# Moving the first two head pairs onto the DMA-transposed fp16 weight path, with early value-range scales, new home placement and a relocated gate reduction

A Trainium2 kernel in Tile, reviewed for correctness before it was run.

## The reference

~~~python
import jax, jax.numpy as jnp
from jax import lax
import numpy as np
D_MODEL = 1024
BATCH = 1
SEQ = 1024
DEPTH = 1
CHUNK = 64
Q_BLOCK = 128
HEAD_DIM = 64
FOX_HEADS = 8
SB_HEADS = 8
FOX_WIDTH = FOX_HEADS * HEAD_DIM
SB_WIDTH = SB_HEADS * HEAD_DIM
MIX_WIDTH = FOX_WIDTH + SB_WIDTH
IN_SPLITS = (FOX_WIDTH, FOX_WIDTH, FOX_WIDTH, FOX_WIDTH, FOX_HEADS,
             SB_WIDTH, SB_WIDTH, SB_WIDTH, SB_WIDTH)
IN_WIDTH = 4 * FOX_WIDTH + FOX_HEADS + 4 * SB_WIDTH
DEEPNORM_ALPHA = (2.0 * DEPTH) ** 0.25
DEEPNORM_BETA = (8.0 * DEPTH) ** -0.25
LN_EPS = 1e-5
kernel_name = "hybrid_fox_stickbreaking_deepnorm_adaln"
def _layer_norm(x, gain=None, bias=None):
    xf = x.astype(jnp.float32)
    mu = jnp.mean(xf, axis=-1, keepdims=True)
    var = jnp.mean(jnp.square(xf - mu), axis=-1, keepdims=True)
    y = (xf - mu) * lax.rsqrt(var + LN_EPS)
    if gain is not None:
        y = y * gain.astype(jnp.float32) + bias.astype(jnp.float32)
    return y
def _split_columns(h):
    outs, off = [], 0
    for w in IN_SPLITS:
        outs.append(h[..., off:off + w])
        off += w
    return outs
def _to_heads(t, n_heads):
    b, s, _ = t.shape
    return t.reshape(b, s, n_heads, HEAD_DIM).transpose(0, 2, 1, 3)
def _from_heads(t):
    b, h, s, d = t.shape
    return t.transpose(0, 2, 1, 3).reshape(b, s, h * d)
def _fox_block(q, k, v, f_q, f_k, q_pos, k_pos):
    scale = HEAD_DIM ** -0.5
    s = jnp.einsum('bhqd,bhkd->bhqk', q, k).astype(jnp.float32) * scale
    s = s + (f_q[..., :, None] - f_k[..., None, :])
    causal = k_pos[None, :] <= q_pos[:, None]
    s = jnp.where(causal, s, -jnp.inf)
    p = jax.nn.softmax(s, axis=-1)
    return jnp.einsum('bhqk,bhkd->bhqd', p.astype(v.dtype), v)
def _stick_breaking_block(q, k, v, q_pos, k_pos):
    scale = HEAD_DIM ** -0.5
    z = jnp.einsum('bhqd,bhkd->bhqk', q, k).astype(jnp.float32) * scale
    strict = k_pos[None, :] < q_pos[:, None]
    log_beta = jax.nn.log_sigmoid(z)
    log_keep = jnp.where(strict, jax.nn.log_sigmoid(-z), 0.0)
    later = lax.cumsum(log_keep, axis=3, reverse=True) - log_keep
    w = jnp.where(strict, jnp.exp(log_beta + later), 0.0)
    return jnp.einsum('bhqk,bhkd->bhqd', w.astype(v.dtype), v)
def setup_inputs(seed: int = 0) -> dict:
    key = jax.random.key(seed)
    ks = jax.random.split(key, 16)
    x = jax.random.normal(ks[0], (BATCH, SEQ, D_MODEL), jnp.float32)
    c = jax.random.normal(ks[1], (BATCH, D_MODEL), jnp.float32)
    w_ada = jax.random.normal(ks[2], (DEPTH, D_MODEL, 3 * D_MODEL), jnp.float32) * (0.5 * D_MODEL ** -0.5)
    b_ada = 0.02 * jax.random.normal(ks[3], (DEPTH, 3 * D_MODEL), jnp.float32)
    col_scale = []
    for idx, w in enumerate(IN_SPLITS):
        is_value = idx in (2, 6)
        col_scale.append(jnp.full((w,), DEEPNORM_BETA if is_value else 1.0, jnp.float32))
    col_scale = jnp.concatenate(col_scale)
    w_in = jax.random.normal(ks[4], (DEPTH, D_MODEL, IN_WIDTH), jnp.float32) * (D_MODEL ** -0.5) * col_scale
    b_f = 2.0 + 0.5 * jax.random.normal(ks[5], (DEPTH, FOX_HEADS), jnp.float32)
    w_out = jax.random.normal(ks[6], (DEPTH, MIX_WIDTH, D_MODEL), jnp.float32) * (MIX_WIDTH ** -0.5) * DEEPNORM_BETA
    ln_g = 1.0 + 0.02 * jax.random.normal(ks[7], (DEPTH, D_MODEL), jnp.float32)
    ln_b = 0.02 * jax.random.normal(ks[8], (DEPTH, D_MODEL), jnp.float32)
    return {"x": x, "c": c, "w_ada": w_ada, "b_ada": b_ada, "w_in": w_in, "b_f": b_f,
            "w_out": w_out, "ln_g": ln_g, "ln_b": ln_b}
def reference(x, c, w_ada, b_ada, w_in, b_f, w_out, ln_g, ln_b):
    dtype = x.dtype
    seq = x.shape[1]
    n_blocks = seq // Q_BLOCK
    pos = jnp.arange(seq, dtype=jnp.int32)
    for layer in range(DEPTH):
        mod = jax.nn.silu(c) @ w_ada[layer] + b_ada[layer]
        shift = mod[:, :D_MODEL]
        scale = mod[:, D_MODEL:2 * D_MODEL]
        gate = mod[:, 2 * D_MODEL:]
        u = (_layer_norm(x) * (1.0 + scale[:, None, :].astype(jnp.float32))
             + shift[:, None, :].astype(jnp.float32)).astype(dtype)
        h = u @ w_in[layer]
        fq, fk, fv, fg, ff, sq, sk, sv, sg = _split_columns(h)
        log_f = jax.nn.log_sigmoid(ff.astype(jnp.float32) + b_f[layer].astype(jnp.float32))
        f_cum = jnp.cumsum(log_f, axis=1).transpose(0, 2, 1)
        fq, fk, fv = _to_heads(fq, FOX_HEADS), _to_heads(fk, FOX_HEADS), _to_heads(fv, FOX_HEADS)
        sq, sk, sv = _to_heads(sq, SB_HEADS), _to_heads(sk, SB_HEADS), _to_heads(sv, SB_HEADS)
        fox_out, sb_out = [], []
        for i in range(n_blocks):
            qs, ke = i * Q_BLOCK, (i + 1) * Q_BLOCK
            q_pos, k_pos = pos[qs:ke], pos[:ke]
            fox_out.append(_fox_block(fq[:, :, qs:ke], fk[:, :, :ke], fv[:, :, :ke],
                                      f_cum[:, :, qs:ke], f_cum[:, :, :ke], q_pos, k_pos))
            sb_out.append(_stick_breaking_block(sq[:, :, qs:ke], sk[:, :, :ke], sv[:, :, :ke],
                                                q_pos, k_pos))
        y_fox = _from_heads(jnp.concatenate(fox_out, axis=2)) * jax.nn.silu(fg)
        y_sb = _from_heads(jnp.concatenate(sb_out, axis=2)) * jax.nn.silu(sg)
        y = jnp.concatenate([y_fox, y_sb], axis=-1) @ w_out[layer]
        resid = DEEPNORM_ALPHA * x.astype(jnp.float32) + gate[:, None, :].astype(jnp.float32) * y.astype(jnp.float32)
        x = _layer_norm(resid, ln_g[layer], ln_b[layer]).astype(dtype)
    return x
_drawn_inputs = setup_inputs
def setup_inputs(seed=0):
    import zlib
    import numpy as np
    out = dict(_drawn_inputs(seed))
    spreads = {}
    factors = {'b_ada': 8.0, 'b_f': 64.0, 'ln_g': 8.19, 'ln_b': 8.56}
    for name, (base, spread) in spreads.items():
        noise = np.random.default_rng([zlib.crc32(name.encode()), seed]).standard_normal(out[name].shape)
        drawn = base * np.exp(spread * noise) if base else spread * noise
        out[name] = __import__('jax').numpy.asarray(drawn.astype(out[name].dtype))
    for name, factor in factors.items():
        out[name] = (out[name] * factor).astype(out[name].dtype)
    return out
~~~

## The kernel before

This version passed the check below.

Parts that the change does not touch are left out, as marked.

~~~python
from contextlib import ExitStack
import concourse.bass as bass
import concourse.tile as tile
from concourse import mybir
from concourse.masks import make_identity
from concourse._compat import with_exitstack
F32 = mybir.dt.float32
F32R = mybir.dt.float32r
F16 = mybir.dt.float16
BF16 = mybir.dt.bfloat16
AF = mybir.ActivationFunctionType
ALU = mybir.AluOpType
P = 128
SEQ = 1024
D = 1024
NB = 8
NPAIR = 8
HD = 64
EPS = 1e-5
ALPHA = 2.0 ** 0.25
SCALE = HD ** -0.5
MASKED = -1.0e30
BIG = 3.0e38
UP = 2.0 ** 15
FIRST_CROSSED = 2
@with_exitstack
def tile_hybrid_layer(
    ctx: ExitStack,
    tc: tile.TileContext,
    x: bass.AP,
    c_t: bass.AP,
    b_ss: bass.AP,
    b_gate: bass.AP,
    w_ss: bass.AP,
    w_gate: bass.AP,
# ... lines 36 to 43 left out
):
    nc = tc.nc
    cp = ctx.enter_context(tc.tile_pool(name="const", bufs=1))
    sb = ctx.enter_context(tc.tile_pool(name="sb", bufs=1))
    ps = ctx.enter_context(tc.tile_pool(name="ps", bufs=1, space=bass.MemoryType.PSUM))
    dr = ctx.enter_context(tc.tile_pool(name="dr", bufs=1, space=bass.MemoryType.DRAM))
    def big(tag, bufs, name, dt=F32, shape=None):
        return sb.tile(shape or [P, 1024], dt, tag=tag, bufs=bufs, name=name)
    def att_tile(name, dt=F32):
        return big("att", 6, name, dt)
    def pt_tile(name, dt=F32R, shape=None):
        return big("pt", 3, name, dt, shape or [P, 2, 1024])
    def acc_tile(name):
        return ps.tile([P, 512], F32, tag="acc", bufs=2, name=name)
    def pv_tile(name, which=0):
        return ps.tile([P, 512], F32, tag=f"pv{which}", bufs=1, name=name)
    s_turn, pools = [0], []
    def free_pool(name):
        while pools:
            pools.pop().close()
        pools.append(ExitStack())
        return pools[0].enter_context(tc.tile_pool(name=name, bufs=1, space=bass.MemoryType.PSUM))
    two_banks = [free_pool("ps_t")]
    ctx.callback(lambda: [p_.close() for p_ in pools])
    def t_tile(name):
        return two_banks[0].tile([P, 512], F32, tag="T", bufs=2, name=name)
    def s_tile(name, one_of=1):
        if one_of == 2 and not s_turn[0]:
            two_banks[0] = free_pool("ps_s")
        s_turn[0] += one_of - 1
        return (two_banks[0] if s_turn[0] % 2 else ps).tile([P, 2, 512], F32, tag="S", bufs=1, name=name)
    RING = 5
    WARM = (4, 1, 1, 1, 1)
    NORM_ON = {6: nc.vector, 7: nc.vector}
    FGATE = 7
    FLOG = 8
    FROW = 16
    GATE = 20
    NORM_SPACE = 5
    NORM_AT = 18
    def after(*instructions):
        stack = ExitStack()
        for i in instructions:
            stack.enter_context(tc.issue_after(i.ins))
        return stack
    ident = cp.tile([P, P], F32, tag="ident", name="ident")
    make_identity(nc, ident)
    causal = cp.tile([P, P], F32, tag="causal", name="causal")
    nc.gpsimd.memset(causal, 0.0)
    nc.gpsimd.affine_select(out=causal, in_=causal, pattern=[[-1, P]], base=0,
                            channel_multiplier=1, compare_op=ALU.is_ge, fill=MASKED)
    ones = cp.tile([P, 1], F32, tag="ones", name="ones")
    nc.gpsimd.memset(ones, 1.0)
    half = cp.tile([P, 1], F32R, tag="half", name="half")
    nc.gpsimd.memset(half.bitcast(F32), 0.5)
    qz = [[cp.tile([P, P], F32R, tag=f"qz{h}{b}", name=f"qz{h}{b}") for b in range(2)] for h in range(2)]
    for h in range(2):
        for t in qz[h]:
            nc.gpsimd.memset(t.bitcast(F32), 0.0)
    gate = cp.tile([P, D], F32, tag="gate", name="gate")
    mhalf = cp.tile([P, 1], F32, tag="mhalf", name="mhalf")
    nc.gpsimd.memset(mhalf, -0.5)
    y_dr = dr.tile([NPAIR, P, SEQ], F32, tag="y_dr", name="y_dr")
    f_dr = dr.tile([8, SEQ], F32, tag="f_dr", name="f_dr")
    def raw_tile(name):
        return sb.tile([P, 528], F32, tag="wraw", bufs=2, name=name)
    def ring_w(key):
        return [sb.tile([P, 528], F32R, tag=tag, bufs=RING, name=f"{tag}_{key}") for tag in ("whi", "wlo")]
    def fetch_w(key, src, n, scale=None, home=None):
        raw = raw_tile(f"raw_{key}")[:, :n]
        nc.sync.dma_start(raw, src)
        if scale is not None:
            nc.gpsimd.tensor_tensor(raw, raw, scale, op=ALU.mult)
        hi, lo = home or ring_w(key)
        nc.gpsimd.tensor_scalar(hi[:, :n], raw, 1.0, 1.0, op0=ALU.mult, op1=ALU.mult)
        nc.gpsimd.tensor_tensor(lo[:, :n], raw, hi.bitcast(F32)[:, :n], op=ALU.subtract)
        return hi, lo
    def fetch_half(p, m, h):
# ... lines 122 to 124 left out
    E = mybir.EngineType
# ... lines 126 to 129 left out
    c_sb = cp.tile([P, NB], F32, tag="c_sb", name="c_sb")
# ... lines 131 to 137 left out
    def load_ss(kb):
        t = sb.tile([P, 2, D], F32, tag="v", bufs=3, name=f"wss_{kb}")
# ... lines 140 to 144 left out
    bss_sb = cp.tile([P, NB, 2], F32, tag="bss", name="bss_sb")
# ... lines 146 to 150 left out
    cm = cp.tile([P, NB], F32, tag="cm", name="cm")
    sc = cp.tile([P, NB], F32, tag="sc", name="sc")
# ... lines 153 to 165 left out
    def ln_finish(st, name):
        mv = sb.tile([P, 2], F32, tag="mv", bufs=3, name=f"mv_{name}")
        aggr[0] = nc.vector.bn_aggr(mv, st)
        rs = sb.tile([P, 2], F32, tag="rs", bufs=3, name=f"rs_{name}")
# ... lines 170 to 172 left out
    def ln_stats(src, name, behind):
        st = sb.tile([P, 3, 6], F32, tag="st", bufs=3, name=f"st_{name}")[:, :2, :]
# ... lines 175 to 180 left out
    modc = cp.tile([P, NB, 2], F32, tag="modc", name="modc")
# ... lines 182 to 213 left out
    xT = {}
    def u_turn(kb, a=0, b=512, tp=None, tiles=None):
        tp = xT[kb, a] = tp or t_tile(f"xT_{kb}_{a}")
        for t in tiles or range(a // P, b // P):
# ... lines 218 to 254 left out
    def evac_g(p, ch, acc, sg):
        s = slice(ch * 512, ch * 512 + 512)
        first = nc.scalar.activation(sg[:, s], acc, AF.Tanh, scale=0.5)
        nc.vector.scalar_tensor_tensor(sg[:, s], sg[:, s], 1.0, acc, op0=ALU.add, op1=ALU.mult)
        return first
    def m_step(acc, tiles, kt, ch):
        hi, lo = tiles[kt // 4]
        c = slice((kt % 4) * P, (kt % 4) * P + P)
        s = slice(ch * 512, ch * 512 + 512)
        nc.tensor.matmul(acc, hi[:, c], u_hi[kt][:, s], start=(kt == 0), stop=False)
        nc.tensor.matmul(acc, hi[:, c], u_lo[kt][:, s], start=False, stop=False)
        nc.tensor.matmul(acc, lo[:, c], u_hi[kt][:, s], start=False, stop=(kt == NB - 1))
    qst, kst, klo, sgt, vt = {}, {}, {}, {}, {}
    key_casts = []
# ... lines 269 to 275 left out
    def evac_m(p, m, ch, acc, heads=(0, 1)):
# ... lines 277 to 280 left out
        else:
            return evac_g(p, ch, acc, sgt[p])
    def gen_m(p, m):
        tiles = fetch_m(p, m)
        yield
# ... lines 286 to 293 left out
                yield
    fsb = cp.tile([P, 8, NB], F32, tag="fsb", name="fsb")
    flf = cp.tile([P, 1 + 8 * NB], F32, tag="flf", name="flf")
    nc.gpsimd.memset(flf[:, 0:1], 0.0)
    later = cp.tile([P, 8, NB], F32, tag="later", name="later")
    nc.gpsimd.memset(later, 1.0)
    nc.gpsimd.memset(later[:, :, 0:1], 0.0)
    v_evacs = []
    v_up, v_down, v_two = {}, {}, {}
    def gen_ranges():
        for _ in range(NORM_AT):
            yield
        nc.gpsimd.tensor_copy(modc[:, 1, :], bss_sb[:, 1, :])
        m2 = rng[:, 0:2]
        nc.vector.tensor_reduce(out=m2, in_=modc.rearrange("p k i -> p i k"), op=ALU.max,
                                axis=mybir.AxisListType.X, apply_absolute_value=True)
        nc.vector.tensor_tensor(rng[:, 2:3], m2[:, 0:1], m2[:, 1:2], op=ALU.add)
        fr = modc.rearrange("p k i -> p (k i)")[:, :12]
        for g in range(1, 4):
            n = 528 if g == 1 else 512
            for h in range(4):
                raw = raw_tile(f"n{g}_{h}")[:, :n]
                nc.sync.dma_start(raw, w_vf[h] if g == 1 else w_v[g - 1, h])
                at = 4 * g - 4 + h
                nc.vector.tensor_tensor_reduce(out=raw, in0=raw, in1=raw, op0=ALU.mult, op1=ALU.add, scale=1.0,
                                               scalar=0.0, accum_out=fr[:, at:at + 1])
                for _ in range(NORM_SPACE):
                    yield
        row = t_tile("u_row")[0:1, :P]
        nc.tensor.transpose(row, rng[:, 2:3], ident)
        nc.vector.tensor_reduce(out=rng[0:1, 3:4], in_=row, op=ALU.max, axis=mybir.AxisListType.X)
        yield
        yield
        yield
        yield
        ps_r = t_tile("ranges")
        nc.tensor.matmul(ps_r[:, 0:1], ones[0:1, :].to_broadcast([1, P]), rng[0:1, 3:4], start=True, stop=True)
        nc.tensor.matmul(ps_r[:, 4:16], ones.to_broadcast([P, P]), fr, start=True, stop=True)
        top = rng[:, 4:5]
        nc.vector.tensor_scalar(top, ps_r[:, 0:1], 1.0e-30, None, op0=ALU.max)
        nc.vector.reciprocal(top, top)
        up, down = rng[:, 5:8], rng[:, 8:11]
        nc.vector.tensor_reduce(out=up, in_=ps_r[:, 4:16].rearrange("p (g h) -> p g h", h=4), op=ALU.add,
                                axis=mybir.AxisListType.X)
        nc.vector.tensor_scalar(up, up, 1.0e-30, None, op0=ALU.max)
        nc.gpsimd.tensor_tensor(up, up, mhalf.to_broadcast([P, 3]), op=ALU.pow)
        nc.gpsimd.tensor_scalar(up, up, top, 900.0, op0=ALU.mult, op1=ALU.mult)
        nc.vector.reciprocal(down, up)
        nc.vector.tensor_scalar(down, down, 1.0 / UP, None, op0=ALU.mult)
        for g in range(1, 4):
            v_up[g], v_down[g] = up[:, g - 1:g], down[:, g - 1:g]
    rng = bss_sb.rearrange("p k i -> p (k i)")
    def make_v(g):
        if 2 * g >= FIRST_CROSSED:
            v_two[g] = sb.tile([P, 2, NB, 256], F16, tag="v", bufs=3, name=f"v_g{g}")
            for i in range(2):
                vt[2 * g + i] = v_two[g][:, i]
            return
        for p in (2 * g, 2 * g + 1):
            vt[p] = sb.tile([P, NB, 256], F32R, tag="v", bufs=3, name=f"v_{p}")
    def v_tile(g, t, acc, quarters):
        n = 264 if g == 1 else 256
        ts_ = slice(t * P, (t + 1) * P)
        for kt in range(NB):
            hi, lo = quarters[kt // 2]
            s = slice((kt % 2) * n, (kt % 2) * n + n)
            nc.tensor.matmul(acc[:, :n], u_hi[kt][:, ts_], hi[:, s], start=(kt == 0), stop=False)
            nc.tensor.matmul(acc[:, :n], u_lo[kt][:, ts_], hi[:, s], start=False, stop=False)
            nc.tensor.matmul(acc[:, :n], u_hi[kt][:, ts_], lo[:, s], start=False, stop=(kt == NB - 1))
            if kt in (1, 3, 5):
                yield
        if g in v_two:
            v5 = v_two[g][:, :, t].rearrange("p i (x c) -> p i x c", c=HD)
            a5 = acc[:, :256].rearrange("p (i x c) -> p i x c", i=2, c=HD)
            up = v_up[g][:, 0:1]
            nc.scalar.activation(v5[:, :, 0::3, :], a5, AF.Copy, scale=up)
            for i in range(2):
                nc.vector.scalar_tensor_tensor(v5[:, i, 1:3, :], a5[:, i], up, v5[:, i, 0::3, :],
                                               op0=ALU.mult, op1=ALU.subtract)
        for i in range(0 if g in v_two else 2):
            v4 = vt[2 * g + i].rearrange("p t (x c) -> p t x c", c=HD)
            a4 = acc[:, i * P:(i + 1) * P].rearrange("p (x c) -> p x c", c=HD)
            v_evacs.append(nc.scalar.copy(v4[:, t, 0::3, :], a4))
            v_evacs.append(nc.vector.tensor_tensor(v4[:, t, 1:3, :], a4, v4.bitcast(F32)[:, t, 0::3, :],
                                                   op=ALU.subtract))
        if g == 1:
            nc.vector.tensor_tensor(fsb[:, :, t], acc[:, 256:264], bf_sb, op=ALU.add)
        yield
    def gen_v(g, quarters=None, tiles=range(NB)):
        n = 264 if g == 1 else 256
        if quarters is None:
            quarters = []
            for h in range(4):
                src = w_vf[h] if g == 1 else w_v[g - (g > 1), h]
                quarters.append(fetch_w(f"v{g}_{h}", src, 2 * n))
        yield
        yield
# ... lines 391 to 394 left out
    def gen_forget():
        ff = fsb.rearrange("p h t -> p (h t)")
        ab = cp.tile([P, 64], F32, tag="fab", name="fab")
        lf = flf[:, 1:]
        nc.vector.scalar_tensor_tensor(ab, ff, -1.0, ff, op0=ALU.mult, op1=ALU.max)
        for _ in range(FGATE):
            yield
        with after(*gates):
            nc.scalar.activation(ab, ab, AF.Sigmoid)
            logs = nc.scalar.activation(ab, ab, AF.Ln)
        with after(logs):
            nc.scalar.activation(cm, c_sb, AF.Sigmoid)
        for _ in range(FLOG):
            yield
        with after(*lows[-1:]):
            nc.vector.scalar_tensor_tensor(lf, ff, 0.0, ab, op0=ALU.min, op1=ALU.add)
        pre = ff
        nc.vector.tensor_tensor_scan(pre, flf[:, 0:64], later.rearrange("p h t -> p (h t)"), initial=0.0,
                                     op0=ALU.add, op1=ALU.mult)
        for _ in range(FROW - 8):
            yield
        scratch = att_tile("fscratch")
        tri, fr = scratch[:, :P], scratch[:64, P:2 * P]
        nc.gpsimd.memset(tri, 1.0)
        nc.gpsimd.affine_select(out=tri, in_=tri, pattern=[[1, P]], base=0,
                                channel_multiplier=-1, compare_op=ALU.is_ge, fill=0.0)
        for _ in range(8):
            yield
        f_ps = s_tile("f_ps", 2)
        fp = f_ps[:, 0, :64]
        nc.tensor.matmul(fp, tri, lf, start=True, stop=False)
        nc.tensor.matmul(fp, ones.to_broadcast([P, P]), pre, start=False, stop=True)
        fc = cp.tile([P, 64], F32, tag="fab", name="fc")
        nc.scalar.activation(fc, fp, AF.Copy, scale=-1.0)
        yield
        yield
        ft = f_ps[:64, 1, :P]
        nc.tensor.transpose(ft, fc, ident)
        nc.scalar.copy(fr, ft)
        nc.sync.dma_start(f_dr.rearrange("h (t p) -> (h t) p", p=P), fr)
        yield
    fb = {}
    def load_fb(hh):
        fb[hh] = att_tile(f"fb_{hh}")
        nc.scalar.dma_start(fb[hh], f_dr[hh:hh + 1, :].to_broadcast([P, SEQ]))
    st_w, st_pt = {}, {}
    zq = {}
    turn = [0, 0]
    def att_query(u):
        p, h, i = u
        zq[u] = z = qz[h][turn[h] % 2]
        turn[h] += 1
        r = slice(h * HD, h * HD + HD)
        nc.scalar.copy(z[r, :], qst[p][h].bitcast(F32)[r, i * P:i * P + P])
    homes, parts_at = {}, []
    HOMES = ((1, 12), (2, 0), (1, 0), (0, 0))
    LAST_HOMES = ((2, 0), (2, 4), (4, 0), (4, 8), (0, 0), (1, 0), (4, 0), (0, 0))
    def home(n):
        if n not in homes:
            homes[n] = (pt_tile(f"home_{n}", F16, [P, 2 * NB, 256]) if n < 3 else
                        sb.tile([P, 2 * NB, 256], F16, tag="v", bufs=3, name=f"home_{n}"))
        return homes[n]
    def place(taken, spaces, n):
        def last_use(c):
            return max((t for t, (m, a, b) in enumerate(taken) if m == c[0] and a < c[1] + n and c[1] < b), default=-1)
        m, a = min(((m, a) for m, lo, hi in spaces for a in range(lo, hi - n + 1)), key=last_use)
        taken.append((m, a, a + n))
        return home(m)[:, a:a + n, :]
    def two_parts(u):
        two = place(parts_at, ((3, 0, 16), (2, 8, 16)), u[2] + 1)
        return two.rearrange("p b (x c) -> p b x c", x=2)
    def cross(u, two):
        p, h, i = u
        j, qo = i // 2, (i % 2) * P
        if (p, h, j) not in st_pt:
            m, a = (LAST_HOMES if p == NPAIR - 1 else HOMES)[j if p < NPAIR - 1 else 2 * j + h]
            st_pt[p, h, j] = home(m)[:, a:a + 4 * j + 4, :]
        sent[:] = [nc.sync.dma_start(st_pt[p, h, j][:, :2 * i + 2, qo:qo + P],
                                     two.rearrange("p b x c -> p (b x c)"), transpose=True)]
    owed, sent, stores = [], [], []
    def pay(*last):
        while owed:
            owed.pop(0)(*last)
    def send(k):
        while stores and stores[0][0] < k:
            with after(*sent):
                nc.sync.dma_start(*stores.pop(0)[1:])
    masks, scaled, lows, gates = [], [], [], []
    def att_causal(u):
        p, h, i = u
        if p >= 4:
            if not masks:
                masks.append(pv_tile("causal_ps", 1)[:, :P])
                nc.vector.tensor_copy(masks[0], causal)
            f = fb[2 * (p - 4) + h]
            dg = slice(i * P, i * P + P)
            nc.vector.tensor_tensor(f[:, dg], f[:, dg], masks[0], op=ALU.add)
    def att_scores(u, following):
        p, h, i = u
        z = zq.pop(u)
        ke = (i + 1) * P
        ns = 1 if ke <= 512 else 2
        w = ke // ns
        qs = slice(i * P, i * P + P)
        if p >= 4:
            f = fb[2 * (p - 4) + h]
        S = s_tile(f"S_{p}_{h}_{i}", 1 if k_of[u] < 16 * FIRST_CROSSED + LAG else 2)
        halves = range(ns) if p >= 4 else range(ns)[::-1]
        for s in halves:
            ks = slice(s * w, s * w + w)
            nc.tensor.matmul(S[:, s, :w], qst[p][h][:, qs], kst[p][h][:, ks], start=True, stop=False)
            masked = p == NPAIR - 1 and s == ns - 1
            nc.tensor.matmul(S[:, s, :w], z, klo[p][:, ks], start=False, stop=not masked)
            if masked:
                nc.tensor.matmul(S[:, s, w - P:w], ident, causal, start=False, stop=True)
        v3 = lambda a: a[:, :ke].rearrange("p (a b) -> p a b", a=ns)
        if p >= 4:
            a = att_tile(f"a_{p}_{h}_{i}")
            nm = sb.tile([P, 1], F32, tag="nm", bufs=4, name=f"nm_{p}_{h}_{i}")
            l = sb.tile([P, 1], F32, tag="l", bufs=4, name=f"l_{p}_{h}_{i}")
            with after(*lows):
                reduced = nc.vector.tensor_tensor_reduce(out=v3(a), in0=S[:, :ns, :w], in1=v3(f),
                                               op0=ALU.add, op1=ALU.min, scale=-1.0, scalar=BIG,
                                               accum_out=nm)
            pay(reduced)
            if following and following[0] < NPAIR - 1:
                att_causal(following)
            nc.scalar.activation(a[:, :ke], a[:, :ke], AF.Exp, scale=-1.0, bias=nm, accum_out=l)
            nc.vector.reciprocal(l, l)
            nc.vector.tensor_scalar(l, l, UP, None, op0=ALU.mult)
            two = two_parts(u)
            hi, lo = two[:, :, 0, :], two[:, :, 1, :]
            ab = a[:, :ke].rearrange("p (b c) -> p b c", c=P)
            scaled[:] = [*scaled[-3:], nc.scalar.activation(hi, ab, AF.Copy, scale=l)]
            def rest(last):
                with after(last):
                    lows[:] = [nc.vector.scalar_tensor_tensor(lo, ab, l, hi, op0=ALU.mult, op1=ALU.subtract)]
                cross(u, two)
            owed.append(rest)
        else:
            kp = att_tile(f"kp_{p}_{h}_{i}")
            be = att_tile(f"be_{p}_{h}_{i}")
            with after(*key_casts):
                for s in halves:
                    nc.scalar.activation(kp[:, s * w:s * w + w], S[:, s, :w], AF.Sigmoid, scale=-1.0)
            key_casts.clear()
            last_act = nc.scalar.activation(v3(be), S[:, :ns, :w], AF.Sigmoid)
# ... lines 542 to 544 left out
            last_dve = nc.vector.tensor_tensor_scan(rv, rv, floor[:, :ke - lo], initial=0.0,
                                                    op0=ALU.mult, op1=ALU.max)
            if lo:
                rv = kp[:, :lo][:, ::-1]
                last_dve = nc.vector.tensor_tensor_scan(rv, rv, floor[:, P:P + 1].to_broadcast([P, lo]),
                                                        initial=kp[:, lo:lo + 1], op0=ALU.mult, op1=ALU.max)
            nc.gpsimd.tensor_tensor(be[:, :ke - 1], be[:, :ke - 1], kp[:, 1:ke], op=ALU.mult)
            nc.gpsimd.memset(be[:, ke - 1:ke], 0.0)
            if p < FIRST_CROSSED:
                st_w[u] = be
            else:
                bb = be[:, :ke].rearrange("p (b c) -> p b c", c=P)
                def rest(last, act=None):
                    two = two_parts(u)
                    hi, lo = two[:, :, 0, :], two[:, :, 1, :]
# ... lines 560 to 612 left out
    def att_sum(acc, p, h, j):
# ... lines 614 to 616 left out
        ty = sb.tile([P, 512], F32, tag="ty", bufs=2, name=f"ty_{p}_{h}_{j}")
# ... lines 618 to 633 left out
        else:
            if p < FIRST_CROSSED:
                nc.sync.dma_start(y_dr[p, r, qs], yt[r, :])
            else:
                stores.append((now[0], y_dr[p, r, qs], yt[r, :]))
    def chain(gens):
        for g in gens:
            yield from g
    def beside(main, *sides):
        for x_ in main:
            for side in sides:
# ... lines 645 to 649 left out
    START = ((0, 0), (0, 1), (0, 2), (1, 0), (1, 1))
    NW = 4
# ... lines 652 to 661 left out
    def load_w4(kb, n=1):
# ... lines 663 to 665 left out
        for d in range(n):
            raw_w["k", kb + d] = raw[:, :, d * P:(d + 1) * P]
    def load_w1(h, raw=None):
        raw = start_raw(1) if raw is None else raw
        nc.sync.dma_start(raw, w_qkg[START[NW][0], START[NW][1], h])
        raw_w["h", h] = raw.rearrange("p (m c) -> p m c", m=4)
    def start_split(key):
# ... lines 673 to 683 left out
        split_at[key] = (in_turn(nc.vector.tensor_copy, h3, raw_w[key]) if key == ("k", 1)
                         else nc.scalar.copy(h3, raw_w[key]),
                         nc.gpsimd.tensor_tensor(l3, raw_w[key], h3.bitcast(F32), op=ALU.subtract))
    def start_steps(ns, accs, kb, a=0, b=512, parts=(0, 1), ends=None):
        first, last = ends or (kb == 0, kb == NB - 1)
        s = slice(a, b)
# ... lines 690 to 716 left out
    FIRST = 256
    norm_x(3, 0, FIRST)
    mod_terms(0)
    for t in range(4):
        u_turn(0, tp=xt_early, tiles=(t,))
        u_turn(1, tp=acc0[NW], tiles=(t,))
        busy(WARM[1 + t], acc0[NW - 1], 4 if t < 2 else 2)
    start_split(("k", 0))
    rounded = u_split(0)
    mod_terms(1)
    with after(rounded):
        norm_x(3, FIRST, D)
    start_split(("k", 1))
# ... lines 730 to 735 left out
    ALL = range(NW + 1)
    v0_w, v0_raw = {}, {}
    spare = big("sg", 2, "v0_w2", F32R)
    v0_home = {2: (spare[:, :512], spare[:, 512:]),
               3: [sb.tile([P, 512], F32R, tag="ty", bufs=2, name=f"v0_w3_{x}") for x in range(2)]}
    def v0_load(n):
        if n == 0:
            home = sb.tile([P, 4, 512], F32R, tag="v", bufs=3, name="v0_home")
            v0_home.update({m: (home[:, 2 * m], home[:, 2 * m + 1]) for m in range(2)})
        v0_raw[n] = start_raw(1)
        nc.sync.dma_start(v0_raw[n], w_v[0, n])
    def v0_split(n):
        hi, lo = v0_w[n] = v0_home[n]
        nc.scalar.copy(hi, v0_raw[n])
        nc.gpsimd.tensor_tensor(lo, v0_raw[n], hi.bitcast(F32), op=ALU.subtract)
    for kb in range(NB):
        last = kb == NB - 1
        if last:
            start_steps(ALL[:2], acc0, kb)
            for n in range(2):
                evac_m(*START[n], 0, acc0[n])
            start_steps(ALL[2:], acc0, kb)
            break
        start_steps(ALL[:4], acc0, kb, parts=(0,))
        if kb == 0:
            u_turn(2, tp=xt_early)
        elif kb > 1:
            u_turn(kb + 1, tp=xt_early)
        with after(*split_at["k", kb + 1][:1] if kb == 1 else ()):
            rounded = u_split(kb + 1) if kb == 0 else u_round(kb + 1)
        if kb == 0:
            with after(rounded):
                start_split(("h", 0))
            mod_terms(2)
        else:
            parts = range(2 if kb + 2 < NB else 0)
            mod_terms(kb + 2, parts[:1])
            rest = in_turn(u_rest, kb + 1)
            mod_terms(kb + 2, parts[1:])
        if kb == 0:
# ... lines 776 to 785 left out
        elif kb + 2 < NB:
            with after(rounded):
                if kb == 3:
                    start_split(("h", 1))
# ... lines 790 to 801 left out
        if kb == 5:
            with after(*split_at["k", NB - 1]):
                for n in range(4):
                    v0_split(n)
            norm_stats(4)
            norm_stats(5)
            norm_x(4)
        if kb == 6:
            with after(rest, aggr[0]):
                norm_stats(6)
            make_v(0)
    wg = {}
    def load_gate(kt):
        wg[kt] = att_tile(f"wg_{kt}")
        nc.sync.dma_start(wg[kt], w_gate[kt])
    def gate_term(kt, h):
        s = slice(h * 512, h * 512 + 512)
        if kt == 0:
            nc.vector.tensor_scalar(gate[:, s], wg[kt][:, s], sc[:, 0:1], None, op0=ALU.mult)
        else:
            nc.vector.scalar_tensor_tensor(gate[:, s], wg[kt][:, s], sc[:, kt:kt + 1], gate[:, s],
                                           op0=ALU.mult, op1=ALU.add)
    def gen_gate():
        b = att_tile("bg")
        nc.sync.dma_start(b, b_gate.to_broadcast([P, D]))
        for _ in range(GATE):
            yield
        parts = []
        for h in range(2):
            s = slice(h * 512, h * 512 + 512)
            hi, lo = (t[:, :512] for t in ring_w(f"gate_{h}"))
            nc.gpsimd.tensor_scalar(hi, gate[:, s], 1.0, 1.0, op0=ALU.mult, op1=ALU.mult)
            nc.gpsimd.tensor_tensor(lo, gate[:, s], hi.bitcast(F32), op=ALU.subtract)
            parts.append((hi, lo))
            for _ in range(4):
                yield
        for h in range(2):
            s = slice(h * 512, h * 512 + 512)
            gp = t_tile(f"gate_{h}")
            for i, part in enumerate(parts[h]):
                nc.tensor.matmul(gp, half.to_broadcast([P, P]), part, start=(i == 0), stop=(i == 1))
            nc.vector.scalar_tensor_tensor(gate[:, s], b[:, s], 0.5, gp, op0=ALU.mult, op1=ALU.add)
            yield
            yield
    def late_round(kb):
        u_turn(kb, 512, 1024)
        return u_round(kb, 512, 1024), u_rest(kb, 512, 1024)
    make_g(0)
    late_acc = s_tile("st_late")
    def v_first(t, acc):
        for _ in v_tile(0, t, acc, v0_w):
            pass
    v_first(0, late_acc[:, 0, :])
    norm_stats(7, (v_evacs[1], aggr[0]), (v_evacs[3],))
    with after(*v_evacs):
        for t in (5, 6, 7):
            norm_x(t)
    v_first(1, t_tile("v_0_1"))
    for kt in range(4):
        load_gate(kt)
    v_first(2, late_acc[:, 1, :])
    with after(*late_round(0)):
        gated = evac_m(*START[2], 0, acc0[2])
    with after(gated):
        rounded = late_round(1)
    v_first(3, acc_tile("v_0_3"))
    acc1 = [late_acc[:, 0, :], late_acc[:, 1, :], acc_tile("st_g0b")]
    evacs = [(3, 0), (3, 1), (4, 0), (4, 1)]
    for kb in range(NB):
# ... lines 871 to 873 left out
        if kb < NB - 1:
            with after(rounded[1]):
                gate_term(kb, 0)
                gate_term(kb, 1)
        if kb < 4:
            load_gate(kb + 4)
        if kb < len(evacs):
            n, h = evacs[kb]
            with after(*rounded):
                evac_m(*START[n], 0, acc0[n], (h,))
    v0_w.update((n, fetch_w(f"v0_{n}b", w_v[0, n], 512)) for n in (2, 3))
    held = att_tile("st_held")
    first = nc.scalar.copy(held[:, :512], acc1[0])
    last = nc.vector.tensor_copy(held[:, 512:], acc1[1])
    with after(first, last):
        evac_m(*START[2], 1, acc1[2])
    with after(last):
        gate_term(NB - 1, 0)
        gate_term(NB - 1, 1)
# ... lines 893 to 904 left out
    bf_sb = cp.tile([P, 8], F32, tag="bf", name="bf_sb")
# ... lines 906 to 938 left out
    OUT_ORDER = (2, 3, 0, 1, 4, 5, 6, 7)
# ... lines 940 to 956 left out
    def o_half(t, h):
# ... lines 958 to 960 left out
        if h == 0:
            xr = big("k", 4, f"xr_{t}")
            nc.sync.dma_start(xr, x[ts_, :])
            res[t] = (att_tile(f"r_{t}"), xr, sb.tile([P, 3, 6], F32, tag="st", bufs=3, name=f"st_b{t}")[:, :ng, :])
# ... lines 965 to 971 left out
        if h == ng - 1:
# ... lines 973 to 983 left out
            if not last:
                for j in range(2):
                    first(j)
                    second(cuts[j], mid[j])
                    if t not in OUT_ORDER[:2]:
                        nc.sync.dma_start(out[ts_, cuts[j]], r[:, cuts[j]])
                if t in OUT_ORDER[:2]:
                    nc.sync.dma_start(out[ts_, :], r)
                return
            for j in (1, 0, 2):
# ... lines 994 to 1000 left out
            nc.scalar.dma_start(out[ts_, cuts[0]], r[:, cuts[0]])
            rest = slice(cuts[1].start, c.stop)
            nc.sync.dma_start(out[ts_, rest], r[:, rest])
    def gen_out_first(t):
        for pr in range(NPAIR - 1):
            for h in range(2):
                o_step(t, h, pr)
                yield
    def gen_out_last(t):
        for h in range(2):
            o_step(t, h, NPAIR - 1)
            o_half(t, h)
            yield
    def gen_out(t):
        for h in range(len(groups(t))):
            for pr in range(NPAIR):
                o_step(t, h, pr)
                if pr == NPAIR - 1:
                    o_half(t, h)
                yield
# ... lines 1021 to 1028 left out
                m_step(accs[ch], tiles, kt, ch)
            if n == NB - 1:
                for ch in (1, 0):
                    evac_m(p, 2, ch, accs[ch])
            split_wo(n)
            yield
            yield
    fillers = chain([
        beside(chain([gen_rest(), gen_v(0, v0_w, range(4, NB)), gen_m(1, 2), gen_m(2, 0), gen_m(2, 1)]),
               gen_gate(), gen_ranges()),
        gen_v(1),
        beside(chain([gen_m(2, 2), gen_m(3, 0), gen_m(3, 1), gen_m(3, 2)]), gen_forget()),
        gen_m(4, 0), gen_m(4, 1), gen_v(2),
        gen_m(4, 2), gen_m(5, 0), gen_m(5, 1), gen_m(5, 2),
        gen_m(6, 0), gen_m(6, 1), gen_v(3), gen_m(6, 2), gen_m(7, 0), gen_m(7, 1),
        gen_last_g(7),
    ])
    FILL = (52, 72, 68, 68, 72, 72, 58, 16)
    LEAD = 2
    LAG = 2
    LAG_CROSSED = 5
    W0 = 100.0
    OUT0 = 5
    TAIL = (2, 2, 2, 2, 2, 2, 4, 4, 4, 4, 8)
    G7 = 6
    HELD = {4: (1, 1), 5: (0, 0), 6: (1, 0), 10: (0, 1)}
    FIRST_UNITS = 5
    LNLOAD = 7
    YFIRST = 4
    YLOAD = (7, 9, 12, 14, 16)
    done = [0]
    def fill(want):
        while done[0] < want:
            done[0] += 1
            next(fillers, None)
    def order(p):
        if p == 0:
            return [(p, h, i + d) for i in (0, 4) for h in range(2) for d in range(4)]
        if p < FIRST_CROSSED:
            return [(p, h, i) for h in range(2) for i in range(NB)]
        if p < 4:
            return [(p, h, i + d) for h in range(2) for i in (6, 4, 2, 0) for d in range(2)]
        if p < NPAIR - 1:
            return [(p, h, i) for h in range(2) for i in reversed(range(NB))]
        return [(p, h, i + d) for i in (2, 0, 4, 6) for h in range(2) for d in range(2)]
    units = [u for p in range(NPAIR) for u in order(p)]
    k_of = {u: k for k, u in enumerate(units)}
    want = [0.0]
    for p in range(NPAIR):
        size = [W0 + u[2] + 1 for u in order(p)]
        if p == 0:
            size[:FIRST_UNITS] = [1.5 * w for w in size[:FIRST_UNITS]]
        if p == NPAIR - 1:
            size = [1] * G7 + [0] * (16 - G7)
        for w in size:
            for _ in range(2):
                want.append(want[-1] + FILL[p] * w / (2 * sum(size)))
    want += [want[-1]] * 16
    due = {}
    for k, u in enumerate(units):
        due.setdefault(k + (LAG if u[0] < FIRST_CROSSED else LAG_CROSSED), []).append(u)
    seen = set()
    ready = []
    LAST = 16 * (NPAIR - 1)
    tail = chain([gen_out_first(OUT_ORDER[0]), gen_out_last(OUT_ORDER[0])] + [gen_out(t) for t in OUT_ORDER[1:]])
    fill(4)
    def weights_turn(k):
        now[0] = k
        if k >= len(units):
            pay(*lows)
        while ready and k not in due:
            att_pv(*ready.pop(0))
        for u in due.get(k, ()):
            if u[0] < FIRST_CROSSED:
                att_transpose(u, ready)
            else:
                while ready:
                    att_pv(*ready.pop(0))
            seen.add(u)
            if (u[0], u[1], u[2] ^ 1) in seen:
                ready.append((u[0], u[1], u[2] // 2))
                if u[0] >= FIRST_CROSSED:
                    att_pv(*ready.pop(0))
    def scores_turn(k):
        if k < len(units):
# ... lines 1114 to 1116 left out
            if k == 0:
                att_query(units[0])
            issued = att_scores(units[k], units[k + 1] if k + 1 < len(units) else None)
            if k == 16 * 4 - 1:
                att_causal(units[k + 1])
# ... lines 1122 to 1161 left out
_OUTS = [((1024, 1024), 'float32')]
# ... lines 1163 to 1190 left out
def kernel(**inputs):
# ... lines 1192 to 1198 left out
    for name, v in _layout(inputs).items():
        a = _np.ascontiguousarray(v)
        arrays[f"in_{name}_dram"] = a
        args.append(nc.dram_tensor(f"in_{name}_dram", a.shape, _mybir.dt.from_np(a.dtype), kind="ExternalInput").ap())
    for i, (shape, dtype) in enumerate(_OUTS):
        dt = _mybir.dt.from_np(_np.dtype(dtype))
        args.append(nc.dram_tensor(f"out_{i}_dram", shape, dt, kind="ExternalOutput").ap())
# ... lines 1206 to 1210 left out
~~~

## The change

The change sets `FIRST_CROSSED = 0`, so every head pair sends its attention weights as fp16 high and low parts through the crossbar DMA transpose. No pair transposes them on the TensorE any more. The fp16 value scale for group 0 must therefore exist before the first value tile, so the range code is split into small helpers and run for group 0 during the start phase, using the spent `xt_early` bank, `cm` and `bss_sb`. Both two-bank score buffers alternate from the first unit, so the gate and range reductions move from `t_tile` to `s_tile`. Pair 0 gets its own `FIRST_HOMES` table and unit order so that transposed blocks fit the three homes.

~~~diff
--- before.py
+++ after.py
@@ -21,9 +21,9 @@
 SCALE = HD ** -0.5
 MASKED = -1.0e30
 BIG = 3.0e38
 UP = 2.0 ** 15
-FIRST_CROSSED = 2
+FIRST_CROSSED = 0
 @with_exitstack
 def tile_hybrid_layer(
     ctx: ExitStack,
     tc: tile.TileContext,
@@ -77,9 +77,8 @@
     NORM_ON = {6: nc.vector, 7: nc.vector}
     FGATE = 7
     FLOG = 8
     FROW = 16
-    GATE = 20
     NORM_SPACE = 5
     NORM_AT = 18
     def after(*instructions):
         stack = ExitStack()
@@ -299,51 +298,52 @@
     nc.gpsimd.memset(later, 1.0)
     nc.gpsimd.memset(later[:, :, 0:1], 0.0)
     v_evacs = []
     v_up, v_down, v_two = {}, {}, {}
+    rng = bss_sb.rearrange("p k i -> p (k i)")[:, 4:]
+    def range_sums():
+        nc.gpsimd.tensor_copy(modc[:, 1, :], bss_sb[:, 1, :])
+        m2 = bss_sb[:, 0, :]
+        nc.vector.tensor_reduce(out=m2, in_=modc.rearrange("p k i -> p i k"), op=ALU.max,
+                                axis=mybir.AxisListType.X, apply_absolute_value=True)
+        return nc.vector.tensor_tensor(rng[:, 0:1], m2[:, 0:1], m2[:, 1:2], op=ALU.add)
+    def range_top(row):
+        nc.tensor.transpose(row, rng[:, 0:1], ident)
+        return nc.vector.tensor_reduce(out=rng[0:1, 1:2], in_=row, op=ALU.max, axis=mybir.AxisListType.X)
+    def range_inverse(top_ps):
+        nc.tensor.matmul(top_ps, ones[0:1, :].to_broadcast([1, P]), rng[0:1, 1:2], start=True, stop=True)
+        top = rng[:, 2:3]
+        nc.vector.tensor_scalar(top, top_ps, 1.0e-30, None, op0=ALU.max)
+        nc.vector.reciprocal(top, top)
+    def range_scales(norm_ps, fr, g0, n):
+        nc.tensor.matmul(norm_ps, ones.to_broadcast([P, P]), fr, start=True, stop=True)
+        up, down = rng[:, 3 + g0:3 + g0 + n], rng[:, 7 + g0:7 + g0 + n]
+        nc.vector.tensor_reduce(out=up, in_=norm_ps.rearrange("p (g h) -> p g h", h=4), op=ALU.add,
+                                axis=mybir.AxisListType.X)
+        nc.vector.tensor_scalar(up, up, 1.0e-30, None, op0=ALU.max)
+        nc.gpsimd.tensor_tensor(up, up, mhalf.to_broadcast([P, n]), op=ALU.pow)
+        nc.gpsimd.tensor_scalar(up, up, rng[:, 2:3], 900.0, op0=ALU.mult, op1=ALU.mult)
+        nc.vector.reciprocal(down, up)
+        nc.vector.tensor_scalar(down, down, 1.0 / UP, None, op0=ALU.mult)
+        for g in range(n):
+            v_up[g0 + g], v_down[g0 + g] = up[:, g:g + 1], down[:, g:g + 1]
+    def square(out, w, at):
+        return nc.vector.tensor_tensor_reduce(out=out, in0=w, in1=w, op0=ALU.mult, op1=ALU.add, scale=1.0,
+                                              scalar=0.0, accum_out=at)
     def gen_ranges():
         for _ in range(NORM_AT):
             yield
-        nc.gpsimd.tensor_copy(modc[:, 1, :], bss_sb[:, 1, :])
-        m2 = rng[:, 0:2]
-        nc.vector.tensor_reduce(out=m2, in_=modc.rearrange("p k i -> p i k"), op=ALU.max,
-                                axis=mybir.AxisListType.X, apply_absolute_value=True)
-        nc.vector.tensor_tensor(rng[:, 2:3], m2[:, 0:1], m2[:, 1:2], op=ALU.add)
         fr = modc.rearrange("p k i -> p (k i)")[:, :12]
         for g in range(1, 4):
             n = 528 if g == 1 else 512
             for h in range(4):
                 raw = raw_tile(f"n{g}_{h}")[:, :n]
                 nc.sync.dma_start(raw, w_vf[h] if g == 1 else w_v[g - 1, h])
                 at = 4 * g - 4 + h
-                nc.vector.tensor_tensor_reduce(out=raw, in0=raw, in1=raw, op0=ALU.mult, op1=ALU.add, scale=1.0,
-                                               scalar=0.0, accum_out=fr[:, at:at + 1])
+                square(raw, raw, fr[:, at:at + 1])
                 for _ in range(NORM_SPACE):
                     yield
-        row = t_tile("u_row")[0:1, :P]
-        nc.tensor.transpose(row, rng[:, 2:3], ident)
-        nc.vector.tensor_reduce(out=rng[0:1, 3:4], in_=row, op=ALU.max, axis=mybir.AxisListType.X)
-        yield
-        yield
-        yield
-        yield
-        ps_r = t_tile("ranges")
-        nc.tensor.matmul(ps_r[:, 0:1], ones[0:1, :].to_broadcast([1, P]), rng[0:1, 3:4], start=True, stop=True)
-        nc.tensor.matmul(ps_r[:, 4:16], ones.to_broadcast([P, P]), fr, start=True, stop=True)
-        top = rng[:, 4:5]
-        nc.vector.tensor_scalar(top, ps_r[:, 0:1], 1.0e-30, None, op0=ALU.max)
-        nc.vector.reciprocal(top, top)
-        up, down = rng[:, 5:8], rng[:, 8:11]
-        nc.vector.tensor_reduce(out=up, in_=ps_r[:, 4:16].rearrange("p (g h) -> p g h", h=4), op=ALU.add,
-                                axis=mybir.AxisListType.X)
-        nc.vector.tensor_scalar(up, up, 1.0e-30, None, op0=ALU.max)
-        nc.gpsimd.tensor_tensor(up, up, mhalf.to_broadcast([P, 3]), op=ALU.pow)
-        nc.gpsimd.tensor_scalar(up, up, top, 900.0, op0=ALU.mult, op1=ALU.mult)
-        nc.vector.reciprocal(down, up)
-        nc.vector.tensor_scalar(down, down, 1.0 / UP, None, op0=ALU.mult)
-        for g in range(1, 4):
-            v_up[g], v_down[g] = up[:, g - 1:g], down[:, g - 1:g]
-    rng = bss_sb.rearrange("p k i -> p (k i)")
+        range_scales(s_tile("ranges", 2)[:, 0, :12], fr, 1, 3)
     def make_v(g):
         if 2 * g >= FIRST_CROSSED:
             v_two[g] = sb.tile([P, 2, NB, 256], F16, tag="v", bufs=3, name=f"v_g{g}")
             for i in range(2):
@@ -365,12 +365,13 @@
         if g in v_two:
             v5 = v_two[g][:, :, t].rearrange("p i (x c) -> p i x c", c=HD)
             a5 = acc[:, :256].rearrange("p (i x c) -> p i x c", i=2, c=HD)
             up = v_up[g][:, 0:1]
-            nc.scalar.activation(v5[:, :, 0::3, :], a5, AF.Copy, scale=up)
+            upper = nc.scalar.activation(v5[:, :, 0::3, :], a5, AF.Copy, scale=up)
             for i in range(2):
-                nc.vector.scalar_tensor_tensor(v5[:, i, 1:3, :], a5[:, i], up, v5[:, i, 0::3, :],
-                                               op0=ALU.mult, op1=ALU.subtract)
+                v_evacs.append(upper)
+                v_evacs.append(nc.vector.scalar_tensor_tensor(v5[:, i, 1:3, :], a5[:, i], up, v5[:, i, 0::3, :],
+                                                              op0=ALU.mult, op1=ALU.subtract))
         for i in range(0 if g in v_two else 2):
             v4 = vt[2 * g + i].rearrange("p t (x c) -> p t x c", c=HD)
             a4 = acc[:, i * P:(i + 1) * P].rearrange("p (x c) -> p x c", c=HD)
             v_evacs.append(nc.scalar.copy(v4[:, t, 0::3, :], a4))
@@ -447,8 +448,9 @@
         r = slice(h * HD, h * HD + HD)
         nc.scalar.copy(z[r, :], qst[p][h].bitcast(F32)[r, i * P:i * P + P])
     homes, parts_at = {}, []
     HOMES = ((1, 12), (2, 0), (1, 0), (0, 0))
+    FIRST_HOMES = ((2, 0), (0, 8), (0, 0), (2, 8), (1, 0), (0, 0), (2, 0), (1, 0))
     LAST_HOMES = ((2, 0), (2, 4), (4, 0), (4, 8), (0, 0), (1, 0), (4, 0), (0, 0))
     def home(n):
         if n not in homes:
             homes[n] = (pt_tile(f"home_{n}", F16, [P, 2 * NB, 256]) if n < 3 else
@@ -460,15 +462,15 @@
         m, a = min(((m, a) for m, lo, hi in spaces for a in range(lo, hi - n + 1)), key=last_use)
         taken.append((m, a, a + n))
         return home(m)[:, a:a + n, :]
     def two_parts(u):
-        two = place(parts_at, ((3, 0, 16), (2, 8, 16)), u[2] + 1)
+        two = place(parts_at, ((3, 0, 16), (2, 8, 16)) if k_of[u] > 19 else ((3, 0, 16),), u[2] + 1)
         return two.rearrange("p b (x c) -> p b x c", x=2)
     def cross(u, two):
         p, h, i = u
         j, qo = i // 2, (i % 2) * P
         if (p, h, j) not in st_pt:
-            m, a = (LAST_HOMES if p == NPAIR - 1 else HOMES)[j if p < NPAIR - 1 else 2 * j + h]
+            m, a = FIRST_HOMES[2 * j + h] if p == 0 else LAST_HOMES[2 * j + h] if p == NPAIR - 1 else HOMES[j]
             st_pt[p, h, j] = home(m)[:, a:a + 4 * j + 4, :]
         sent[:] = [nc.sync.dma_start(st_pt[p, h, j][:, :2 * i + 2, qo:qo + P],
                                      two.rearrange("p b x c -> p (b x c)"), transpose=True)]
     owed, sent, stores = [], [], []
@@ -497,9 +499,9 @@
         w = ke // ns
         qs = slice(i * P, i * P + P)
         if p >= 4:
             f = fb[2 * (p - 4) + h]
-        S = s_tile(f"S_{p}_{h}_{i}", 1 if k_of[u] < 16 * FIRST_CROSSED + LAG else 2)
+        S = s_tile(f"S_{p}_{h}_{i}", 2)
         halves = range(ns) if p >= 4 else range(ns)[::-1]
         for s in halves:
             ks = slice(s * w, s * w + w)
             nc.tensor.matmul(S[:, s, :w], qst[p][h][:, qs], kst[p][h][:, ks], start=True, stop=False)
@@ -751,11 +753,14 @@
     for kb in range(NB):
         last = kb == NB - 1
         if last:
             start_steps(ALL[:2], acc0, kb)
+            range_top(xt_early[0:1, :P])
             for n in range(2):
                 evac_m(*START[n], 0, acc0[n])
             start_steps(ALL[2:], acc0, kb)
+            range_inverse(xt_early[:, P:P + 1])
+            range_scales(xt_early[:, 2 * P:2 * P + 4], cm[:, :4], 0, 1)
             break
         start_steps(ALL[:4], acc0, kb, parts=(0,))
         if kb == 0:
             u_turn(2, tp=xt_early)
@@ -809,8 +814,13 @@
         if kb == 6:
             with after(rest, aggr[0]):
                 norm_stats(6)
             make_v(0)
+            with after(rest):
+                range_sums()
+                for n in range(4):
+                    square(v_two[0].rearrange("p i t c -> p (i t c)").bitcast(BF16)[:, :512],
+                           v0_raw[n], cm[:, n:n + 1])
     wg = {}
     def load_gate(kt):
         wg[kt] = att_tile(f"wg_{kt}")
         nc.sync.dma_start(wg[kt], w_gate[kt])
@@ -821,12 +831,8 @@
         else:
             nc.vector.scalar_tensor_tensor(gate[:, s], wg[kt][:, s], sc[:, kt:kt + 1], gate[:, s],
                                            op0=ALU.mult, op1=ALU.add)
     def gen_gate():
-        b = att_tile("bg")
-        nc.sync.dma_start(b, b_gate.to_broadcast([P, D]))
-        for _ in range(GATE):
-            yield
         parts = []
         for h in range(2):
             s = slice(h * 512, h * 512 + 512)
             hi, lo = (t[:, :512] for t in ring_w(f"gate_{h}"))
@@ -834,16 +840,18 @@
             nc.gpsimd.tensor_tensor(lo, gate[:, s], hi.bitcast(F32), op=ALU.subtract)
             parts.append((hi, lo))
             for _ in range(4):
                 yield
+        b = att_tile("bg")
+        nc.sync.dma_start(b, b_gate.to_broadcast([P, D]))
+        for _ in range(8):
+            yield
+        gp = s_tile("gate_ps", 2)
         for h in range(2):
             s = slice(h * 512, h * 512 + 512)
-            gp = t_tile(f"gate_{h}")
             for i, part in enumerate(parts[h]):
-                nc.tensor.matmul(gp, half.to_broadcast([P, P]), part, start=(i == 0), stop=(i == 1))
-            nc.vector.scalar_tensor_tensor(gate[:, s], b[:, s], 0.5, gp, op0=ALU.mult, op1=ALU.add)
-            yield
-            yield
+                nc.tensor.matmul(gp[:, h, :], half.to_broadcast([P, P]), part, start=(i == 0), stop=(i == 1))
+            nc.vector.scalar_tensor_tensor(gate[:, s], b[:, s], 0.5, gp[:, h, :], op0=ALU.mult, op1=ALU.add)
     def late_round(kb):
         u_turn(kb, 512, 1024)
         return u_round(kb, 512, 1024), u_rest(kb, 512, 1024)
     make_g(0)
@@ -1034,13 +1042,14 @@
             yield
             yield
     fillers = chain([
         beside(chain([gen_rest(), gen_v(0, v0_w, range(4, NB)), gen_m(1, 2), gen_m(2, 0), gen_m(2, 1)]),
-               gen_gate(), gen_ranges()),
+               gen_ranges()),
         gen_v(1),
         beside(chain([gen_m(2, 2), gen_m(3, 0), gen_m(3, 1), gen_m(3, 2)]), gen_forget()),
         gen_m(4, 0), gen_m(4, 1), gen_v(2),
-        gen_m(4, 2), gen_m(5, 0), gen_m(5, 1), gen_m(5, 2),
+        beside(chain([gen_m(4, 2), gen_m(5, 0)]), gen_gate()),
+         gen_m(5, 1), gen_m(5, 2),
         gen_m(6, 0), gen_m(6, 1), gen_v(3), gen_m(6, 2), gen_m(7, 0), gen_m(7, 1),
         gen_last_g(7),
     ])
     FILL = (52, 72, 68, 68, 72, 72, 58, 16)
@@ -1057,18 +1066,17 @@
     YFIRST = 4
     YLOAD = (7, 9, 12, 14, 16)
     done = [0]
     def fill(want):
-        while done[0] < want:
+        while done[0] < want - 1.0e-6:
             done[0] += 1
             next(fillers, None)
     def order(p):
         if p == 0:
-            return [(p, h, i + d) for i in (0, 4) for h in range(2) for d in range(4)]
-        if p < FIRST_CROSSED:
-            return [(p, h, i) for h in range(2) for i in range(NB)]
+            return [(p, h, i + d) for h in range(2) for i in (0, 2) for d in range(2)] + [
+                (p, h, i + d) for i in (4, 6) for h in range(2) for d in range(2)]
         if p < 4:
-            return [(p, h, i + d) for h in range(2) for i in (6, 4, 2, 0) for d in range(2)]
+            return [(p, h, i + d) for h in range(2) for i in (6, 2, 4, 0) for d in range(2)]
         if p < NPAIR - 1:
             return [(p, h, i) for h in range(2) for i in reversed(range(NB))]
         return [(p, h, i + d) for i in (2, 0, 4, 6) for h in range(2) for d in range(2)]
     units = [u for p in range(NPAIR) for u in order(p)]
~~~

## The check

The check is the build for the chip, then a run in the instruction-level simulator with its race detector on. The run must end, and the outputs must be finite and agree with the reference within bounds. The ways it can end:

A. it passes
B. a data race: two accesses to the same memory (SBUF, PSUM or DRAM) that nothing orders, a PSUM bank conflict among them
C. a semaphore race: a wait that different increments can meet, or an increment or clear that is not ordered with a wait and can change what the wait sees
D. deadlock or hang: instructions wait on each other for ever, whether the build finds the cycle, the simulator stops, or the run times out
E. NaN or inf turns up in an output or on the way
F. wrong values: finite, but they differ from the reference by more than the check allows
G. a read of memory that was never written or still holds another tile's data, or an access out of bounds
H. the build refuses the kernel: no space, an operand or instruction that the hardware rules do not allow, or a check of the builder such as low-precision accumulation
I. the chip stops the program with an error

## The review, before the run

**PSUM pool swap (highest risk).** The first `s_tile(..., 2)` closes `ps_t` and opens `ps_s` in its two banks. That now happens at unit 0, so a later `t_tile` would ask for banks that are gone.
- Visible users after that point were `gen_gate` and `gen_ranges`. Both now take `s_tile(..., 2)`, and neither yields between allocating and reading.
- `gen_forget` already used `s_tile("f_ps", 2)`.
- `late_round` and `v_first(1, t_tile(...))` are emitted before unit 0.
- `gen_rest` is not shown. Its accumulators are presumably `acc`, as the other fillers need after the old swap.

**Scratch reuse in `bss_sb`.** `rng` now starts at flat column 4 and `m2` takes columns 0 and 1. Columns 2 and 3, the block-1 modulation that the late rounds may still need, survive.
- Offsets inside `rng`: sum 0, max 1, top 2, up 3 and 4–6, down 7 and 8–10. That is 11 of 12 columns with no overlap.
- `range_sums` comes at kb 6. The last `mod_terms` is emitted at kb 5 for block 7, so all of `modc` is final.
- `gen_ranges` overwrites `modc` only from the fillers, after the late rounds.

**`xt_early`.** `range_top` writes it at kb 7, after `u_round(7)` and `u_rest(7)` were emitted. The three outputs use disjoint columns (0–127, 128, 256–259). Each is a one-instruction result, so clearing the bank's bits harms no open sum. Tile orders the VectorE reads against the PE writes.

**Squares.** `square` writes a scratch product into `v_two[0]` viewed as BF16 and accumulates into fp32 `cm[:, n:n+1]`. `cm` is dead once the modulation terms are done; `gate_term` reads `sc`. The ScalarE `upper` write follows as a tracked WAW. `v0_raw` now lives until kb 6, which only delays later tiles of its tag. A builder objection to a bf16 `out` here is possible, but the accumulator itself is fp32.

**"v" slots, three.** At unit 1 they hold `v0_home`, `v_g0` and `home_3`; the old code filled the same three with `v0_home`, `v_0` and `v_1`. `v_g1` replaces `v0_home` after the last group-0 tile. By my estimate of the yield counts, `v_g2` starts near filler 232, in pair 3. The last reader of `v_g0` is unit 31, due at turn 36. No cycle.

**Homes for pair 0.** A unit's transpose is emitted one unit later, and its pair is read at odd unit + 5.

| Unit | Write emitted | Region | Previous read |
|---|---|---|---|
| 10 | 11 | home 0 [0:10] | turns 8, 10 |
| 12 | 13 | home 2 [0:14] | turns 6, 12 |
| 14 | 15 | home 1 [0:14] | turn 14 |
| 16 | 17 | home 0 | turn 16 |
| 18 | 19 | home 2 [0:8] | turn 18 |
| 20 | 21 | home 1 [0:12] | turn 20 |

Every reader comes first in code, so Tile makes each a plain WAR. Temporary parts enter home 2 [8:16] only for `k_of[u] > 19`, after the read at turn 18. Pairs 1–3 reuse a home after eight units and read it after six.

**Values written before use.** `(0,0,2)` at turn 14 needs value tiles 0–5. Tile 5 finishes near filler 28, and about 46 fillers have been requested by then.

**`v_evacs`.** It becomes `[upper, stt0, upper, stt1]`, so indices 1 and 3 still name VectorE instructions. The repeated `upper` only repeats an ordering edge.

**Gate.** `gen_gate` needs 17 advances beside a main chain of about 36. The `bg` tile joins roughly two `fb` and two `a` tiles, within six. The ring tiles it waits for belong to earlier code. The result is needed only in the tail.

**Numerics.** The bound is 32·top·‖W‖ scaled by 900/(top·‖W‖), or 28800, below fp16's limit. Weights reach at most 2^15. Pairs 2 and 3 already ran this path correctly.

**Least trust:** the pool swap at unit 0 together with the undisplayed fillers, then the BF16 scratch write.

A 71%, B 3%, C 1%, D 9%, E 2%, F 5%, G 3%, H 5%, I 1%.

Forecast: A.

## The result

The version read memory that it had not written, or went out of bounds.

~~~text
RuntimeError: Attempt to read data for sbuf tensor q_0_1_259 (id: 71) accessed memory that's potentially conflicting with
  - raws_1_170 (line 51, id: 47)
~~~

## The repair

A later version passed the same check. Against the failing version:

~~~diff
--- before.py
+++ after.py
@@ -1054,19 +1054,19 @@
     ])
     FILL = (52, 72, 68, 68, 72, 72, 58, 16)
     LEAD = 2
     LAG = 2
     LAG_CROSSED = 5
     W0 = 100.0
     OUT0 = 5
     TAIL = (2, 2, 2, 2, 2, 2, 4, 4, 4, 4, 8)
     G7 = 6
-    HELD = {4: (1, 1), 5: (0, 0), 6: (1, 0), 10: (0, 1)}
+    HELD = {4: (1, 1), 5: (0, 0), 6: (1, 0), 8: (0, 1)}
     FIRST_UNITS = 5
     LNLOAD = 7
     YFIRST = 4
     YLOAD = (7, 9, 12, 14, 16)
     done = [0]
     def fill(want):
         while done[0] < want - 1.0e-6:
             done[0] += 1
             next(fillers, None)
~~~

## Why

**What HELD schedules.** The start phase parks two accumulators: `first = nc.scalar.copy(held[:, :512], acc1[0])` and `last = nc.vector.tensor_copy(held[:, 512:], acc1[1])`. Of the second-half accumulators in `acc1`, only `START[2]` is evacuated at once, by `evac_m(*START[2], 1, acc1[2])`. `START[0]` is `(0, 0)` and `START[1]` is `(0, 1)`: pair 0, first and second projection.

`HELD = {4: (1, 1), 5: (0, 0), 6: (1, 0), 10: (0, 1)}` lists four later evacuations. The lines that use it are left out. The list `evacs = [(3, 0), (3, 1), (4, 0), (4, 1)]` is unpacked as `n, h`, and both the message and the repair fit the same reading. Key = unit turn, value = (index into `START`, head). So `10: (0, 1)` writes columns 512 to 1023 of pair 0's query tile for head 1, at turn 10. Those columns hold query blocks 4 to 7.

**What the change moved.** Counting out `order(0)`:

| Unit | Before | After |
|---|---|---|
| 0–3 | head 0, blocks 0–3 | same |
| 4–7 | head 1, blocks 0–3 | same |
| 8, 9 | head 0, blocks 4, 5 | same |
| 10, 11 | head 0, blocks 6, 7 | head 1, blocks 4, 5 |
| 12, 13 | head 1, blocks 4, 5 | head 0, blocks 6, 7 |
| 14, 15 | head 1, blocks 6, 7 | same |

Before, head 1 first needed its upper columns at unit 12, two turns after the write. Now unit 10 is `(0, 1, 4)` and needs columns 512 to 639, but the table still says 10.

The unit reads its query tile in two places. `att_query` copies `qst[p][h].bitcast(F32)[r, i * P:i * P + P]`, and the matmul takes `qst[p][h][:, qs]`. Turn 0 alone asks for its own unit, `att_query(units[0])`, which points to later queries being prepared a turn or more ahead. Such a copy for unit 10 stands in code before turn 10's write. Tile follows code order, so the read does not wait for the write behind it.

**Why the message names raws_1.** The query tile took its slot at its first write, the lower half, in `evac_m(*START[n], 0, acc0[n])` at the last `kb`. The upper half of that slot still carried the bytes of the slot's earlier tile. The simulator therefore reports `q_0_1_259` as conflicting with `raws_1_170`.

**The repair.** It changes one entry, `10: (0, 1)` to `8: (0, 1)`. The write again stands two turns before the first unit that needs it, as it did before and as `6: (1, 0)` does for unit 8. This cures the fault: the columns are written before they are read. The other three entries, at 4 to 6, all stand before unit 8, which is in both orders the first unit with a block above 3.

The PSUM pool swap, the range helpers, the scratch in `bss_sb` and `cm`, `FIRST_HOMES`, the fp16 value path and the gate move have nothing to do with it. They stand unchanged in the version that passed.

**Not settled.** The evidence does not show whether `att_query` or the matmul raised the message, where inside a turn the held evacuation is emitted, or whether an entry at 9 would do (not run).

## On a chip

It would do harm: nothing in the printed code makes the read wait for the later write, so the query of block 4, head 1, would be taken at least in part from leftover `raws_1` bytes, giving wrong attention scores without an error. This rests on the code's order of read and write; no run on a chip is shown, nor how far the output would be off.

## The review in hindsight

The review forecast A and gave G 3%. It had the new order in hand: its row "| 10 | 11 | home 0 [0:10] | turns 8, 10 |" is unit `(0, 1, 4)`, since `FIRST_HOMES[5]`, for j = 2 and head 1, is home 0 from 0, and 2·4+2 is 10.

The step that fell short is "Values written before use." It checked only the value tiles, for `(0,0,2)` at turn 14. It did not ask when the queries and keys of pair 0 are complete. `HELD` is never mentioned.

The printed code shows otherwise. `held` receives `acc1[0]` and `acc1[1]`, the second halves of pair 0's first two projections, and no printed line reads `held` again. `HELD` has four values to match: index 0 or 1, each with head 0 and head 1. Setting its keys beside both orders shows the slip: key 10 led its first reader, unit 12, by two turns, and now meets that reader at unit 10.

The lines that consume `HELD` are left out, so its exact place in a turn could not be read. The lost lead of two turns could.

The review put least trust in the pool swap and the bf16 scratch. Both are unchanged in the version that passed.

## What to carry to other kernels

When a change reorders units of work, list every table keyed by the old position and recount each entry against the first reader in the new order. Check every operand of the moved unit, queries and keys as well as values. A tile written in two parts is not ready because its first part is: here the unwritten half still carried the slot's earlier tile. Tile's automatic ordering does not help when the read stands before the write in code.
